# A change to a kernel

A Trainium2 kernel in Tile for eight cores. Each change is traced through the code before it is run; then its result is given, and at the end why.

## The inputs

From the reference program:

~~~python
D_MODEL = 1024
BATCH = 1
SEQ = 256
DEPTH = 2
N_META = 16
CHUNK = 128
PAD = CHUNK
ROPE_THETA = 10000.0
EPS = 1e-6
LB_FLOOR = 1e-30
RET_HEADS = 4
RET_DK = 128
RET_DV = 256
HG_HEADS = 8
HG_DK = 128
HG_DV = 128
DA_HEADS = 8
DA_DH = 64
DA_DV = 2 * DA_DH
N_BRANCH = 3
BRANCH_WIDTH = 1024
D_FF = 2816
CONV_W = 3
Q_BLOCK = 128
MASK_VALUE = -1e30
RET_QK_W = RET_HEADS * RET_DK
RET_V_W = RET_HEADS * RET_DV
HG_K_W = HG_HEADS * HG_DK
HG_V_W = HG_HEADS * HG_DV
DA_QK_W = DA_HEADS * 2 * DA_DH
DA_V_W = DA_HEADS * DA_DV
IN_SPLITS = (RET_QK_W, RET_QK_W, RET_V_W, RET_V_W, HG_K_W, HG_K_W, HG_V_W, HG_V_W, DA_QK_W, DA_QK_W, DA_V_W, N_BRANCH * D_MODEL)
IN_WIDTH = sum(IN_SPLITS)
F32 = jnp.float32
kernel_name = 'hybrid_retention_hgrn2_diffattn_block'
_drawn_inputs = setup_float32
def setup_float32(seed: int = 0) -> dict:
    key = jax.random.key(0)
    ks = jax.random.split(key, 16)
    def nrm(k, shape, scale):
        return jax.random.normal(k, shape, F32) * scale
    return {
        'x': nrm(ks[0], (BATCH, SEQ, D_MODEL), 1.0),
        'meta': nrm(ks[1], (N_META, D_MODEL), 1.0),
        'norm_mix_g': 1.0 + nrm(ks[2], (DEPTH, D_MODEL), 0.02),
        'w_in': nrm(ks[3], (DEPTH, D_MODEL, IN_WIDTH), D_MODEL ** -0.5),
        'w_branch': nrm(ks[4], (DEPTH, N_BRANCH, BRANCH_WIDTH, D_MODEL), BRANCH_WIDTH ** -0.5),
        'w_out': nrm(ks[5], (DEPTH, D_MODEL, D_MODEL), D_MODEL ** -0.5),
        'hg_lb': nrm(ks[6], (DEPTH, HG_K_W), 0.1),
        'da_lambda': nrm(ks[7], (DEPTH, 4, DA_DH), 0.1),
        'da_subln_g': 1.0 + nrm(ks[8], (DEPTH, DA_DV), 0.02),
        'norm_ffn_g': 1.0 + nrm(ks[9], (DEPTH, D_MODEL), 0.02),
        'w_ffn_in': nrm(ks[10], (DEPTH, D_MODEL, 2 * D_FF), D_MODEL ** -0.5),
        'ffn_conv_w': nrm(ks[11], (DEPTH, CONV_W, 2 * D_FF), CONV_W ** -0.5),
        'ffn_conv_b': nrm(ks[12], (DEPTH, 2 * D_FF), 0.01),
        'w_ffn_out': nrm(ks[13], (DEPTH, D_FF, D_MODEL), D_FF ** -0.5),
        'norm_final_g': 1.0 + nrm(ks[14], (D_MODEL,), 0.02),
    }
def setup_float32(seed=0):
    import zlib
    import numpy as np
    out = dict(_drawn_inputs(seed))
    spreads = {}
    factors = {'da_subln_g': 4.753,
     'norm_ffn_g': 2.723,
     'ffn_conv_b': 5.683,
     'norm_final_g': 8.311,
     'hg_lb': 8.0}
    for name, (base, spread) in spreads.items():
        noise = np.random.default_rng([zlib.crc32(name.encode()), seed]).standard_normal(out[name].shape)
        drawn = base * np.exp(spread * noise) if base else spread * noise
        out[name] = __import__('jax').numpy.asarray(drawn.astype(out[name].dtype))
    for name, factor in factors.items():
        out[name] = (out[name] * factor).astype(out[name].dtype)
    return out
def setup_inputs():
    return {k: jnp.asarray(v).astype(jnp.bfloat16) for k, v in setup_float32(0).items()}
~~~

## The kernel

This version passes the check below. Parts that the changes do not touch are left out, as marked.

~~~python
import contextlib
import math
import numpy as np
import concourse.bass as bass
from concourse import mybir
T = 272
T0 = 14
DEPTH = 4
TOL = 150
BIAS = {"hg": 0, "da": 1500, "re": 3000, "rqk": 0}
NM = 16
TILES = [(0, 128), (128, 128), (256, 16)]
LEV = [1, 2, 4, 8, 16, 32, 64, 128, 256]
AX = ("core_a", "core_b", "hbm")
BF = mybir.dt.bfloat16
F32 = mybir.dt.float32
AF = mybir.ActivationFunctionType
OP = mybir.AluOpType
AXL = mybir.AxisListType
def input_shard_spec():
    return {
        "w_branch": (None, None, None, AX),
        "w_out": (None, None, AX),
        "w_ffn_out": (None, None, AX),
        "hg_lb": (None, AX),
    }
def _constants():
# ... lines 28 to 30 left out
    def rope(d):
        inv = 10000.0 ** (-np.arange(0, d, 2, dtype=np.float64) / d)
        ang = inv[:, None] * t[None, :]
        c, s = np.cos(ang), np.sin(ang)
        n = 128 // d
        return (
            np.concatenate([c, c] * n, 0),
            np.concatenate([s, s] * n, 0),
        )
    c1, s1 = rope(128)
    c2, s2 = rope(64)
# ... lines 42 to 50 left out
    hm = np.tile(m, (4, 1, 1)).astype(bf)
# ... lines 52 to 54 left out
        c0 = 0
# ... lines 56 to 64 left out
    def __init__(self, rec, kind, shape, dt, name):
        self.rec, self.kind, self.shape, self.dt, self.name = rec, kind, shape, dt, name
        self.real = None
        self.log = []
        self.uses = 0
        self.slot = None
    def __getitem__(self, idx):
        return View(self, (("idx", idx),), _box(self.shape, idx))
class View:
    def __init__(self, buf, chain, box):
        self.buf, self.chain, self.box = buf, chain, box
    def __getitem__(self, idx):
        return View(self.buf, self.chain + (("idx", idx),), self.box)
    def _m(self, name, *a, **k):
        return View(self.buf, self.chain + ((name, a, k),), self.box)
    def rearrange(self, *a, **k):
        return self._m("rearrange", *a, **k)
    def unsqueeze(self, *a, **k):
        return self._m("unsqueeze", *a, **k)
    def broadcast_to(self, *a, **k):
        return self._m("broadcast_to", *a, **k)
    def real(self):
        x = self.buf.real
        for c in self.chain:
            x = x[c[1]] if c[0] == "idx" else getattr(x, c[0])(*c[1], **c[2])
        return x
# ... lines 91 to 103 left out
def _hit(a, b):
    return all(x[0] < y[1] and y[0] < x[1] for x, y in zip(a, b))
def _res(x):
    return x.real() if isinstance(x, View) else x
class Dyn(View):
    def __init__(self, base, fn):
        super().__init__(base.buf, base.chain, base.box)
        self.fn = fn
    def real(self):
        return self.fn()
def _tile(a, kw):
    up = lambda n: 32 if n <= 32 else 64 if n <= 64 else 128
    k = kw.get("rhs", a[1] if len(a) > 1 else None)
    size = lambda v: v.box[0][1] - v.box[0][0]
    return (up(size(k)), up(size(a[0])))
class Op:
    __slots__ = ("alts", "preds", "succs", "bufs", "prio", "fin", "n", "lat", "bias", "dma", "pre", "pace", "send", "post", "tile")
LAT = {("PE", "S"): 197, ("PE", "V"): 197, ("S", "S"): 143, ("S", "V"): 142, ("V", "V"): 127, ("V", "S"): 128,
       ("S", "G"): 170, ("V", "G"): 155, ("PE", "PE"): 0}
WR = ("out", "accum_out")
class Rec:
    def __init__(self, engines, cap, filler):
        self.eng, self.cap, self.filler = engines, cap, filler
        self.ops, self.group = [], None
        self.slots = {}
    def buf(self, kind, shape, dt, name):
        return Buf(self, kind, list(shape), dt, name)
    def op(self, alts, reads, writes, lat=130, bias=0):
        o = Op()
        o.dma, o.pre, o.pace, o.send, o.tile = 0, 0, False, False, None
        o.alts, o.preds, o.succs, o.bufs, o.n, o.lat, o.bias = alts, set(), [], set(), len(self.ops), lat, bias
# ... lines 135 to 149 left out
        return o
    def dma_op(self, eng, run, reads, writes, cost, bias, issue=420, pre=650, post=1000, paced=False):
        o = self.op([(eng, issue, run)], reads, writes, lat=pre + cost + post, bias=bias)
        o.post = post
        o.dma, o.pre, o.pace = cost, pre, paced
        return o
    def _split(self, a, kw):
        r, w = [], []
        for i, x in enumerate(a):
            (w if i == 0 else r).append(x)
        for k, x in kw.items():
            (w if k in WR else r).append(x)
        return r, w
# ... lines 163 to 175 left out
    def _issue(self, nme, meth, a, kw):
# ... lines 177 to 187 left out
        return getattr(e, meth)(*a2, **k2)
    def begin(self):
        self.group = []
    def end(self):
        g, self.group = self.group, None
        r, w, c = [], [], 0
        for spec, meth, a, kw, cost in g:
            r1, w1 = self._split(a, kw)
            r += r1
            w += w1
            c += cost
        def run():
            for spec, meth, a, kw, cost in g:
                i = self._issue(spec, meth, a, kw)
            return i
        o = self.op([(g[0][0], c, run)], r, w)
        l = [_tile(x[2], x[3]) for x in g]
        o.tile = (l[0], l[-1], sum(x != y for x, y in zip(l, l[1:])))
# ... lines 206 to 218 left out
        slot, uses, fin = {}, {}, {}
        dma, end = 0.0, 0.0
# ... lines 221 to 224 left out
        held, loads, tile = {}, [], [(128, 128)]
        cols = {}
        def rate(t):
            k = int((t + 1774) // 3413)
            if cols.get(k - 1, 0) < 3060:
                return 0.833
            return 0.513 if cols.get(k - 2, 0) >= 3060 else 0.42
        def spend(t, c):
            k = int((t + 1774) // 3413)
            cols[k] = cols.get(k, 0) + c
# ... lines 235 to 339 left out
        for o, e, fn, nf, slots, after in plan:
# ... lines 341 to 350 left out
def kernel(tc, ins, outs):
# ... lines 352 to 361 left out
    with contextlib.ExitStack() as es:
# ... lines 363 to 370 left out
        NPS, NTF, NTB = 7, 12, 13
        fil = pp.tile([128, 512], F32, name="fil")
        fil_src = cp.tile([128, T], BF, name="fil_src")
        def filler(n):
            for _ in range(n):
                nc.tensor.matmul(fil[:, 0:128], lhsT=fil_src[:, 0:128], rhs=fil_src[:, 0:128], start=True, stop=True)
        R = Rec({"PE": nc.tensor, "V": nc.vector, "S": nc.scalar, "G": nc.gpsimd, "SY": nc.sync},
                {"ps": NPS, "tf": NTF, "tb": NTB}, filler)
        def alloc(kind, i):
            if kind == "ps":
                t = pp.tile([128, 512], F32, name=f"ps{i}")
                return {F32: t, BF: t[:].bitcast(BF)}
            return cp.tile([128, T], F32 if kind == "tf" else BF, name=f"{kind}{i}")
        def D(shape, dt, name):
            b = R.buf(None, shape, dt, name)
            b.real = cp.tile(list(shape), dt, name=name)
            return b
        def tf():
            return R.buf("tf", (128, T), F32, "tf")
        def tb():
            return R.buf("tb", (128, T), BF, "tb")
        def ps(dt=F32):
            return R.buf("ps", (128, 512 if dt == F32 else 1024), dt, "ps")
        def tt(out, a, b, op, n=T, fast=False, eng="V"):
            c = (70 + (0.52 if fast else 1.04) * n, 90 + 2.1 * n)
            R(eng, "tensor_tensor", out=out, in0=a, in1=b, op=op, cost=tuple(c[0] if x == "V" else c[1] for x in eng.split("|")))
        def ts(out, a, s1, op0, s2=None, op1=None, n=T, eng="V"):
            ap_ = isinstance(s1, View)
            cv = 70 + 60 * ap_ + (1.04 if a.buf.kind == "ps" else 0.52 if a.buf.dt == F32 else 0.26) * n
            kw = dict(out=out, in0=a, scalar1=s1, scalar2=s2, op0=op0)
            if op1 is not None:
                kw["op1"] = op1
            R(eng, "tensor_scalar", cost=tuple(cv if x == "V" else 120 + 2.7 * n for x in eng.split("|")), **kw)
        def stt(out, a, s, b, op0, op1, n=T):
            R("V", "scalar_tensor_tensor", out=out, in0=a, scalar=s, in1=b, op0=op0, op1=op1, cost=80 + 1.04 * n)
        def act(out, a, f, n=T, **kw):
            c = (52 if a.buf.kind == "ps" else 93) + 0.833 * n + sum(93 if isinstance(v, View) else 0 for v in kw.values())
            R("S", "activation", out, a, f, cost=c, **kw)
        def copy(out, a, n=T, eng="V|S"):
            R(eng, "copy", out=out, in_=a, cost=tuple(70 + 1.04 * n if x == "V" else 52 + 0.833 * n for x in eng.split("|")))
        def mm(out, lhsT, rhs, start, stop, n=T, least=26, **kw):
            R("PE", "matmul", out, lhsT=lhsT, rhs=rhs, start=start, stop=stop, skip_group_check=True,
              cost=0.5 * max(n, least), **kw)
        def tr(out, a, idn, n=128):
            R("PE", "transpose", out, a, idn, cost=0.5 * max(n, 16))
        def memset(x, v, eng="V", n=T):
            R(eng, "memset", x, v, cost=60 + 0.5 * n)
        def dma(out, src, cost=1500, eng="SY", bias=0, paced=False, after=None):
            def run():
                return R.eng[eng].dma_start(out=_res(out), in_=_res(src() if callable(src) else src))
            R.dma_op(eng, run, [src, after], [out], cost, bias, issue=1000 if eng == "G" else 420, paced=paced)
# ... lines 422 to 425 left out
        mats = D((128, 4, 128), BF, "mats")
        sm = D((8, 128), BF, "sm")
        cs = D((128, 4, T), BF, "cs")
        hm = D((128, 6, 32), BF, "hm")
# ... lines 430 to 434 left out
        ident, causal = mats[:, 0, :], mats[:, 3, :]
# ... lines 436 to 450 left out
        def load_pid():
            nonlocal pid
            pid = nc.sync.partition_id()
# ... lines 454 to 459 left out
        def aselect(out, src, op, fill):
            R("G", "affine_select", out=out, in_=src, pattern=[[-1, 128]], compare_op=op, fill=fill, base=0, channel_multiplier=1,
              cost=240)
            R.ops[-1].bias = 60000 if op == OP.is_equal else 30000
# ... lines 464 to 476 left out
        wbuf = {}
        for nm in ("hgf", "hgq", "daq", "dak", "rqk", "hgg", "reg", "mg0", "mg1", "mg2"):
            wbuf[nm] = D((128, 8, 128), BF, f"w_{nm}")
        wbuf["v"] = D((128, 8, 384), BF, "w_v")
        wbuf["f"] = D((128, 2, 8, 352), BF, "w_f")
        W = [dict(wbuf) for _ in range(2)]
# ... lines 483 to 486 left out
        def load_win(l):
            wi = ins["w_in"][l]
            def piece(dst, off):
                for a in ((0, 8),) if l == 0 else ((0, 4), (4, 8)):
                    dma(dst[:, a[0]:a[1]], lambda a=a: wi[128 * a[0]:128 * a[1], bass.ds(off(), 128)].rearrange("(k p) n -> p k n", p=128),
                        182 * (a[1] - a[0]), paced=l == 1)
            base = {"hgf": 4096, "hgq": 3072, "daq": 7168, "dak": 8192, "hgg": 6144, "reg": 2048,
                    "mg0": 10240, "mg1": 11264, "mg2": 12288}
            for nm in ("hgf", "hgq", "daq", "dak"):
                piece(W[l][nm][:], lambda b=base[nm]: pid * 128 + b)
            wv = W[l]["v"]
            piece(wv[:, :, 0:128], lambda: pid * 128 + 5120)
            piece(wv[:, :, 128:256], lambda: pid * 128 + 9216)
            piece(wv[:, :, 256:384], lambda: pid * 128 + 1024)
            piece(W[l]["rqk"][:], lambda: (pid % 2) * 512 + (pid // 2) * 128)
            for nm in ("hgg", "reg", "mg0", "mg1", "mg2"):
                piece(W[l][nm][:], lambda b=base[nm]: pid * 128 + b)
        def load_rest(l):
            for n in (1, 2, 0):
                dma(W[l]["b"][:, n], ins["w_branch"][l, n].rearrange("(p k) n -> p k n", k=8), 800, paced=True)
            dma(W[l]["o"][:, :], ins["w_out"][l].rearrange("(p k) n -> p k n", k=8), 800, paced=True)
            src = ins["w_ffn_out"][l].rearrange("(r c) n -> c r n", c=352)
            for i, n in ((0, 128), (1, 128), (2, 96)):
                for a in ((0, 4), (4, 8)):
                    dma(W[l]["2"][0:n, i, a[0]:a[1]], src[128 * i:128 * i + n, a[0]:a[1]], 182 * (a[1] - a[0]) * n // 128, paced=True)
        def load_wf(l):
            for h in range(2):
                for a in (0, 4):
                    dma(W[l]["f"][:, h, a:a + 4], lambda h=h, a=a: ins["w_ffn_in"][l, 128 * a:128 * a + 512, bass.ds(pid * 352 + 2816 * h, 352)].rearrange(
                        "(k p) n -> p k n", p=128), 1100, paced=True)
        load_win(0)
        dma(cs[:], cs_d[:, :, :], 850)
        dma(hm[:], hm_d[:, :, :], 270)
        dma(lamt[:].rearrange("p l a d -> p (l a d)"), ins["da_lambda"][:, :, :].flatten().rearrange("(p f) -> p f", p=1), 10, "G")
        dma(dec[:], lambda: dec_d[bass.ds(pid // 2, 1)].rearrange("a p q -> (a p) q"), 400)
# ... lines 522 to 524 left out
        for h in range(2):
            dma(cvr[h * 6:h * 6 + 6, 0:352],
                lambda h=h: ins["ffn_conv_w"][:, :, bass.ds(pid * 352 + 2816 * h, 352)].rearrange("l j n -> (l j) n"), 50)
            dma(cvr[12 + h * 2:14 + h * 2, 0:352], lambda h=h: ins["ffn_conv_b"][:, bass.ds(pid * 352 + 2816 * h, 352)], 50)
        load_rest(0)
        load_wf(0)
        ones_f = D((128, T), F32, "ones_f")
        memset(ones_f[:], 1.0)
        epsb = D((128, 1), F32, "epsb")
        memset(epsb[:], 1e-6)
        vt = [D((128, 384), BF, f"vt{j}") for j in range(3)]
        ret_at = D((128, 432), BF, "ret_at")
        wt = D((128, 432), BF, "wt")
        hD = D((128, 3, 128), BF, "hD")
        hO = D((128, 160), BF, "hO")
        q0, q1 = D((128, T), BF, "q0"), D((128, T), BF, "q1")
        q2 = D((128, 48), BF, "q2")
        ub = [D((128, 2 + T), BF, f"u{i}") for i in range(6)]
        for tl in (vt[2], ret_at, wt, hD, q0, q1, q2):
            memset(tl[:], 0.0, "G", 512)
        for u in ub:
            memset(u[:, 0:2], 0.0, "G", 2)
        smT = D((128, 8), F32, "smT")
        p = ps(BF)
        tr(p[:, 0:8], sm[:, :], mats[0:8, 0, 0:8], 8)
        R.ops[-1].bias = 50000
        copy(smT[:], p[:, 0:8], 8)
        D_Hg = D((128, 8, T), BF, "Hg")
        D_r, D_r2, D_rc = D((128, T), F32, "rstd"), D((128, T), F32, "rstd2"), D((128, 2), F32, "rcol")
        F = D((128, 9, T), BF, "F")
        rs = D((128, 2, 2), F32, "rs")
        sk = [F[:, 4 * i:4 * i + 4].rearrange("p a b -> p (a b)") for i in range(3 - 1)] + [F[:, 8]]
        mk = D((128, 16), F32, "mk")
        rq = D((128, 1), F32, "rq")
        R("V", "tensor_reduce", out=mk[:], in_=ident.rearrange("p (t a) -> p t a", a=8), axis=AXL.X, op=OP.add, cost=210)
        for i, xt in enumerate((x0, x1)):
            act(sk[i][:, 0:1024], xt[:], AF.Square, 1024, accum_out=rs[:, i, 0:1])
        act(sk[2][:, 0:128], xq[:], AF.Square, 128, accum_out=rq[:])
        for xt, (o, n) in zip((x0, x1, x2), TILES):
            for hf in range(2):
                p = ps(BF)
                R.begin()
                for k in range(4):
                    kk = 4 * hf + k
                    tr(p[:, 128 * k:128 * k + n], xt[0:n, 128 * kk:128 * kk + 128], mats[0:n, 0, 0:n], n)
                R.end()
                if o == 128 and hf == 1:
                    for k in range(4):
                        act(D_Hg[:, 4 + k, o:o + n], p[:, 128 * k:128 * k + n], AF.Copy, n, scale=smT[:, 4 + k:5 + k])
                    continue
                tt(D_Hg[:, 4 * hf:4 * hf + 4, o:o + n], p[:, 0:512].rearrange("p (k t) -> p k t", k=4)[:, :, 0:n],
                   smT[:, 4 * hf:4 * hf + 4].unsqueeze(2).broadcast_to([128, 4, n]), OP.mult, 4 * n)
        act(rs[:, :, 1], rs[:, :, 0], AF.Ln, 2, scale=1.0 / 1024, bias=epsb[:])
        act(D_rc[:], rs[:, :, 1], AF.Exp, 2, scale=-0.5)
        pr, dr = ps(), tf()
        for j in range(2):
            act(dr[:, 128 * j:128 * j + 128], ident, AF.Copy, 128, scale=D_rc[:, j:j + 1])
        R.begin()
        for j in range(2):
            mm(pr[:, 128 * j:128 * j + 128], ones_f[:, 0:128], dr[:, 128 * j:128 * j + 128], True, True, 512)
        R.end()
        copy(D_r[:, 0:256], pr[:, 0:256], 256)
        pr2, dr2 = ps(), tf()
        ts(dr2[:, 0:16], mk[:], rq[:], OP.mult, n=16)
        mm(pr2[:, 0:16], ones_f[:, 0:128], dr2[:, 0:16], True, True, 100)
        act(dr2[:, 16:32], pr2[:, 0:16], AF.Ln, 16, scale=1.0 / 1024, bias=epsb[:])
        act(D_r[:, 256:272], dr2[:, 16:32], AF.Exp, 16, scale=-0.5)
        p = ps(BF)
        R.begin()
        for xt, (o, n) in zip((x0, x1, x2), TILES):
            tr(p[:, o:o + n], Dyn(xt[0:n, :], lambda xt=xt, n=n: xt.real[0:n, :].rearrange("p (k d) -> p k d", k=8)[:, bass.ds(po_reg, 1), :].rearrange(
                "p a d -> p (a d)")), mats[0:n, 0, 0:n], n)
        R.end()
        copy(hown[:], p[:, 0:T])
        smT2 = D((128, 16), F32, "smT2")
        p = ps(BF)
        tr(p[:, 0:16], sm2[:, :], mats[0:16, 0, 0:16])
        copy(smT2[:], p[:, 0:16], 16)
        cz, sel2 = D((48, 16), F32, "cz"), D((48, 16), F32, "sel2")
        memset(cz[:], 0.0, "V", 16)
        memset(sel2[:], 0.0, "V", 16)
        for a in (0, 32):
            copy(cz[a:a + 16, :], mats[a:a + 16, 3, a:a + 16], 16, "V")
            copy(sel2[a:a + 16, :], mats[a:a + 16, 0, a:a + 16], 16, "V")
        lbc = D((128, 2, 3), F32, "lbc")
        for i, v in enumerate((1e-30, 1.0, -1.0)):
            memset(lbc[:, 0, i:i + 1], v, "V", 1)
        lt = D((128, 4), F32, "lt")
        tt(lt[:, 0:1], smT2[:, 1:2], smT2[:, 0:1], OP.subtract, 1)
        ts(lt[:, 0:1], lt[:, 0:1], -43.0, OP.max, n=1)
        act(lt[:, 1:2], lt[:, 0:1], AF.Exp, 1, scale=-1.0)
        ts(lt[:, 1:2], lt[:, 1:2], 1.0, OP.add, n=1)
        R("V", "reciprocal", out=lt[:, 2:3], in_=lt[:, 1:2], cost=70)
        ts(lbc[:, 1, 0:1], lt[:, 2:3], 1e-30, OP.max, n=1)
        ts(lbc[:, 1, 1:2], lt[:, 2:3], -1.0, OP.mult, 1.0, OP.add, n=1)
        ts(lbc[:, 1, 2:3], lt[:, 2:3], 1.0, OP.mult, -1.0, OP.add, n=1)
        lami = [0.8 - 0.6 * math.exp(-0.3 * l) for l in range(2)]
        lp = D((1, 2, 2, 64), F32, "lp")
        tt(lp[:], lamt[:, :, 0:4:2, :], lamt[:, :, 1:4:2, :], OP.mult, 256)
        ls, nl1 = D((1, 4), F32, "ls"), D((1, 2), F32, "nl1")
        R("V", "tensor_reduce", out=ls[:], in_=lp[:].rearrange("p a b c -> p (a b) c"), axis=AXL.X, op=OP.add, cost=340)
        act(ls[:], ls[:], AF.Exp, 4)
        nlam, sub = D((128, 2), F32, "nlam"), D((128, 2), F32, "sub")
        for l in range(2):
            stt(nl1[:, l:l + 1], ls[:, 2 * l + 1:2 * l + 2], -lami[l], ls[:, 2 * l:2 * l + 1], OP.add, OP.subtract, 1)
            ts(sub[:, l:l + 1], smT2[:, 2 + l:3 + l], 1.0 - lami[l], OP.mult, n=1)
        p = ps()
        mm(p[:, 0:2], ones_f[0:1, 0:128], nl1[:], True, True, 100)
        copy(nlam[:], p[:, 0:2], 2, "V")
        cvT = D((128, 3, 16), F32, "cvT")
        p = ps(BF)
        R.begin()
        for i in range(3):
            tr(p[:, 16 * i:16 * i + 16], cvr[:, 128 * i:128 * i + 128], mats[0:16, 0, 0:16], 16)
        R.end()
        copy(cvT[:].rearrange("p a b -> p (a b)"), p[:, 0:48], 48)
        dg = [D((128, 6, 3, 128), BF, f"dg{l}") for l in range(2)]
        def build_diag(l):
            for h in range(2):
                for i in range(3):
                    for j in range(3):
                        c = h * 6 + l * 3 + j
                        ts(dg[l][:, h * 3 + i, j, :], ident, cvT[:, i, c:c + 1], OP.mult, n=128, eng="V|G")
        coll = es.enter_context(tc.collective(replica_groups=groups, shared_outs=shared, sems=26))
        sem_it = iter(coll.sems)
        def bcast(dst, src, pat="R p f -> S p R f", cost=1547, bias=0, crit=True, **sizes):
            def run():
                sem = next(sem_it)
                inc = coll.remote_dma_broadcast_einops(_res(dst), _res(src), remote_sem=sem, repeat=pat,
                                                       sizes=sizes or None)
                coll.wait_inc(sem, inc, acquire=[_res(dst)])
            R.dma_op("G", run, [src], [dst], cost, bias, issue=60, pre=300, post=200).send = crit
        PERM = "R (a b) f -> S (R a) b f"
        def send_row(src, dst, c0=0):
            q_, pss = tb(), ps()
            tn = T - c0
            act(q_[:, c0:], src[:, c0:T], AF.Square, tn)
            mm(pss[0:1, c0:T], ones_bf[:, 0:1], q_[:, c0:], True, True, tn)
            row = rows[row_it[0] % 2]
            row_it[0] += 1
            copy(row[:, c0:], pss[0:1, c0:T], tn)
            bcast(dst[:, c0:], row[:, c0:], "R p f -> S (R p) f", 60, crit=dst is not Gs)
        def gather_ln(G_, lhs, width, c0=0):
            pr, ln = ps(), tf()
            mm(pr[:, c0:T], lhs, G_[:, c0:], True, True, T - c0)
            act(ln[:, c0:], pr[:, c0:T], AF.Ln, T - c0, scale=1.0 / width, bias=epsb[:])
            return ln
        def rcol(r):
            pc = ps()
            R.begin()
            for j, (o, n) in enumerate(TILES[:2]):
                mm(pc[0:n, j:j + 1], r[0:1, o:o + n], ones_f[0:1, 0:1], True, True, 100)
            R.end()
            copy(D_rc[:, 0:2], pc[:, 0:2], 2)
            return D_rc
        def proj(w, H, c0=0):
            p = ps()
            for hf in range(2):
                R.begin()
                for k in range(4 * hf, 4 * hf + 4):
                    mm(p[:, c0:T], w[:, k, :], H[:, k, c0:], k == 0, k == 7, T - c0)
                R.end()
            return p
        def nlsig(x, c0=0):
            e, L = tf(), tf()
            act(e[:, c0:], x[:, c0:T], AF.Exp, T - c0, scale=-1.0)
            act(L[:, c0:], e[:, c0:], AF.Ln, T - c0, bias=1.0)
            return L
        kf, hq = D((128, T), BF, "kf"), D((128, T), BF, "hq")
        csr = D((128, 4, T), BF, "csr")
        kd = D((128, T), BF, "kd")
        D_sq = F
        pm_, pc_ = D((128, 2, 6, 32), F32, "pm_"), D((128, 2, 32), F32, "pc_")
        pm2 = D((16, 5, 16), F32, "pm2")
        o_hg, o_da, o_re = (D((128, T), BF, f"o{i}") for i in range(3))
        P = [D((128, 2, 256), BF, f"P{j}") for j in range(2)]
        dgm = [D((128, 2, 128), BF, f"dgm{j}") for j in range(2)]
        sml = [[D((128, 2), F32, f"sml{j}{i}") for i in range(3)] for j in range(2)]
        s2, P2, dg2 = D((48, T), F32, "s2"), D((48, T), BF, "P2"), D((48, 16), BF, "dg2")
        nm2, sl2, ri2 = (D((48, 1), F32, f"s2{i}") for i in range(3))
        qkx = D((128, T), BF, "qkx")
        rows = [D((1, T), BF, f"row{i}") for i in range(2)]
        row_it = [0]
        sgb = [D((128, T), BF, f"mg{n}_s") for n in range(3)]
        yb, h1b, h1, h2b, h2 = D((128, T), BF, "yb"), D((128, T), BF, "h1b"), D((128, T), F32, "h1"), D((128, T), BF, "h2b"), D((128, T), F32, "h2")
        ab = [D((128, T), BF, f"a{i}") for i in range(3)]
        hg_ = D((128, T), F32, "hg_")
        hft = D((128, 2, 130), BF, "hft")
        hlo = D((128, T), BF, "hlo")
        wcol = [0, 272, 416]
        for l in range(2):
            w = W[l]
            c0 = T0 * l
            tn = T - c0
            xs = int(1547 * tn / T)
            if l == 0:
                Hg, r, rc = D_Hg, D_r, D_rc
            else:
                Hg, r = Gh, D_r
                act(r[:], gather_ln(Gq2, ones_bf[0:8, :], 1024)[:], AF.Exp, scale=-0.5)
                rc = rcol(r)
            p = proj(w["hgf"], Hg)
            fl = tf()
            tt(fl[:], p[:, :T], r[:], OP.mult)
            ts(fl[:], fl[:], -43.0, OP.max)
            L = nlsig(fl[:])
            sig, lf, cb = tf(), tf(), tf()
            act(sig[:], L[:], AF.Exp, scale=-1.0)
            act(lf[:], sig[:], AF.Ln, scale=lbc[:, l, 1:2], bias=lbc[:, l, 0:1])
            ts(kf[:], sig[:], lbc[:, l, 2:3], OP.mult, lbc[:, l, 1:2], OP.add)
            R("V", "tensor_tensor_scan", out=cb[:], data0=ones_f[:], data1=lf[:], initial=0.0, op0=OP.mult, op1=OP.add, cost=620)
            p = proj(w["hgq"], Hg)
            tt(hq[:], p[:, :T], r[:], OP.mult)
            for i in (2, 3, 0, 1):
                tt(csr[:, i], cs[:, i], r[:], OP.mult, eng="V|G")
            def roped(wname, pm, ti, outs_):
                p = proj(w[wname], Hg)
                qb = tb()
                copy(qb[:], p[:, :T])
                p2 = ps()
                mm(p2[:, :T], mats[:, pm, :], qb[:], True, True)
                t1, t2 = tb(), tb()
                tt(t1[:], qb[:], csr[:, ti], OP.mult, fast=True, eng="V|G")
                tt(t2[:], p2[:, :T], csr[:, ti + 1], OP.mult)
                for dst, lo, hi, a, b in outs_:
                    tt(dst, t1[lo:hi, a:b], t2[lo:hi, a:b], OP.add, n=b - a, fast=True)
            roped("daq", 2, 2, [(q0[0:64, :], 0, 64, 0, T), (q1[64:128, :], 64, 128, 0, T),
                                (q2[0:64, 0:16], 0, 64, 256, T), (q2[64:128, 32:48], 64, 128, 256, T)])
            roped("dak", 2, 2, [(kd[:], 0, 128, 0, T)])
            for j, (o, n) in enumerate(TILES[:2]):
                p = ps()
                for hf in range(4):
                    R.begin()
                    for k in range(2 * hf, 2 * hf + 2):
                        mm(p[0:n, 0:384], Hg[:, k, o:o + n], w["v"][:, k, :], k == 0, k == 7, 384)
                    R.end()
                act(vt[j][0:n, :], p[0:n, 0:384], AF.Copy, 384, scale=rc[0:n, j:j + 1])
            p = ps()
            R.begin()
            for c in range(3):
                for k in range(8):
                    mm(p[:, 16 * c:16 * c + 16], w["v"][:, k, 128 * c:128 * c + 128], Hg[:, k, 256:272], k == 0, k == 7, 16, least=50)
            R.end()
            v2 = tb()
            tt(v2[:, 0:48].rearrange("p (c t) -> p c t", c=3), p[:, 0:48].rearrange("p (c t) -> p c t", c=3),
               r[:, 256:272].unsqueeze(1).broadcast_to([128, 3, 16]), OP.mult, 48)
            p = ps(BF)
            R.begin()
            for c in range(3):
                tr(p[0:16, 128 * c:128 * c + 128], v2[:, 16 * c:16 * c + 16], ident)
            R.end()
            copy(vt[2][0:16, :], p[0:16, 0:384], 384)
            for li, m in enumerate(LEV):
                Dm, E = tf(), tb()
                if m <= 64:
                    nb = T // (2 * m)
                    full = nb * 2 * m
                    def sp(x):
                        return x.rearrange("p (b h m) -> p b h m", h=2, m=m)
                    cv, dv = sp(cb[:, 0:full]), sp(Dm[:, 0:full])
                    mid = cv[:, :, 0, m - 1:m].broadcast_to([128, nb, m])
                    tt(dv[:, :, 1, :], cv[:, :, 1, :], mid, OP.subtract, full // 2, eng="V|G")
                    tt(dv[:, :, 0, :], mid, cv[:, :, 0, :], OP.subtract, full // 2, eng="V|G")
                else:
                    full = min(2 * m, T)
                    ts(Dm[:, m:full], cb[:, m:full], cb[:, m - 1:m], OP.subtract, n=full - m)
                    ts(Dm[:, 0:m], cb[:, 0:m], cb[:, m - 1:m], OP.subtract, -1.0, OP.mult, n=m)
                act(E[:, 0:full], Dm[:, 0:full], AF.Exp, full)
                if m <= 64:
                    ev, fv, kv, qv = sp(E[:, 0:full]), sp(F[:, li, 0:full]), sp(kf[:, 0:full]), sp(hq[:, 0:full])
                    tt(fv[:, :, 0, :], ev[:, :, 0, :], kv[:, :, 0, :], OP.mult, full // 2, m > 1, "V|G")
                    tt(fv[:, :, 1, :], ev[:, :, 1, :], qv[:, :, 1, :], OP.mult, full // 2, m > 1, "V|G")
                else:
                    tt(F[:, li, 0:m], E[:, 0:m], kf[:, 0:m], OP.mult, m, True, "V|G")
                    tt(F[:, li, m:full], E[:, m:full], hq[:, m:full], OP.mult, full - m, True, "V|G")
            pd = ps()
            for v in range(6):
                def pick(a, b):
                    return (kf[:, a:b], hq[:, a:b]) if v == 0 else (F[:, v - 1, a:b], F[:, v - 1, a:b])
                R.begin()
                for j in range(2):
                    for g in range(4):
                        o = 128 * j + 32 * g
                        lt_, rt_ = pick(o, o + 32)
                        c = (j * 6 + v) * 32
                        mm(pd[32 * g:32 * g + 32, c:c + 32], lt_, rt_, True, True, 12, least=12, tile_position=(0, 32 * g))
                if v < 5:
                    lt_, rt_ = pick(256, 272)
                    mm(pd[0:16, 384 + 16 * v:400 + 16 * v], lt_, rt_, True, True, 12, least=12)
                R.end()
            tt(pm_[:], pd[:, 0:384].rearrange("p (j v q) -> p j v q", j=2, v=6),
               hm[:].unsqueeze(1).broadcast_to([128, 2, 6, 32]), OP.mult, 384)
            R("V", "tensor_reduce", out=pc_[:], in_=pm_[:].rearrange("p j v q -> p j q v"), axis=AXL.X, op=OP.add, cost=470)
            for g in range(4):
                copy(hD[32 * g:32 * g + 32, 0:2, 32 * g:32 * g + 32], pc_[32 * g:32 * g + 32], 64)
            tt(pm2[:], pd[0:16, 384:464].rearrange("p (v q) -> p v q", v=5), hm[0:16, 0:5, 0:16], OP.mult, 80)
            R("V", "tensor_reduce", out=hD[0:16, 2, 0:16], in_=pm2[:].rearrange("p v q -> p q v"), axis=AXL.X, op=OP.add, cost=150)
            po = ps()
            R.begin()
            for a in (0, 64, 128, 192):
                b = a % 128
                mm(po[b:b + 32, a + 32:a + 64], F[:, 5, a:a + 32], F[:, 5, a + 32:a + 64], True, True, 32, tile_position=(0, b))
            R.end()
            R.begin()
            for o in (0, 128):
                mm(po[0:64, o + 64:o + 128], F[:, 6, o:o + 64], F[:, 6, o + 64:o + 128], True, True, 64)
            R.end()
            R.begin()
            mm(po[:, 256:384], F[:, 7, 0:128], F[:, 7, 128:256], True, True, 128)
            mm(po[:, 384:400], F[:, 8, 0:128], F[:, 8, 256:272], True, True, 16)
            mm(po[:, 400:416], F[:, 8, 128:256], F[:, 8, 256:272], True, True, 16)
            R.end()
            pov = po[:, 0:256].rearrange("p (j q) -> p j q", j=2)
            copy(hD[0:64, 0:2, 64:128], pov[0:64, :, 64:128], 128)
            copy(hD[0:32, 0:2, 32:64], pov[0:32, :, 32:64], 64)
            copy(hD[64:96, 0:2, 96:128], pov[64:96, :, 96:128], 64)
            copy(hO[:], po[:, 256:416], 160)
            oh = ps()
            R.begin()
            for j, (o, n) in enumerate(TILES):
                mm(oh[:, o:o + n], vt[j][:, 0:128], hD[:, j, 0:n], j == 0, False, n)
            mm(oh[:, 128:272], vt[0][:, 0:128], hO[:, 0:144], False, False, 144)
            mm(oh[:, 256:272], vt[1][:, 0:128], hO[:, 144:160], False, True, 16)
            R.end()
            def sumsq(srcs):
                pss = ps()
                for i, s_ in enumerate(srcs):
                    q_ = tb()
                    act(q_[:], s_, AF.Square)
                    mm(pss[:, :T], ones_bf[:], q_[:], i == 0, i == len(srcs) - 1)
                ln = tf()
                act(ln[:], pss[:, :T], AF.Ln, scale=1.0 / (128 * len(srcs)), bias=epsb[:])
                return ln
            def gate(wname):
                p = proj(w[wname], Hg, c0)
                g_, gc = tb(), tb()
                tt(g_[:, c0:], p[:, c0:T], r[:, c0:], OP.mult, tn)
                ts(gc[:, c0:], g_[:, c0:], -43.0, OP.max, n=tn)
                return g_, nlsig(gc[:], c0)
            def gated(src, ln, gl, dst):
                ln, src, dst = (v[:, c0:T] for v in (ln, src, dst))
                g_, L = gl
                s_ = tb()
                L2 = tf()
                stt(L2[:, c0:T], ln, 0.5, L[:, c0:T], OP.mult, OP.add, tn)
                act(s_[:, c0:T], L2[:, c0:T], AF.Exp, tn, scale=-1.0)
                s3 = tb()
                tt(s3[:, c0:T], s_[:, c0:T], g_[:, c0:T], OP.mult, tn, fast=True)
                tt(dst, src, s3[:, c0:T], OP.mult, tn)
            ghg = gate("hgg")
            lnh = sumsq([oh[:, :T]])
            gated(oh, lnh, ghg, o_hg)
            bcast(Go[1][:, :, c0:], o_hg[:, c0:], PERM, cost=xs, crit=False, bias=BIAS["hg"], b=8)
            pw = ps()
            for j, (o, n) in enumerate(TILES):
                kn = o + n
                p = ps()
                if j < 2:
                    R.begin()
                    for m, qz in enumerate((q0, q1)):
                        mm(p[:, 256 * m:256 * m + kn], qz[:, o:o + n], kd[:, 0:kn], m == 0, False, kn)
                        mm(p[:, 256 * m + o:256 * m + kn], ident, causal, False, m == 1, 128)
                    R.end()
                    sv = p[:].rearrange("p (m k) -> p m k", m=2)[:, :, 0:kn]
                    nmx, sl, ri = sml[j]
                    R("V", "tensor_reduce", out=nmx[:], in_=sv, axis=AXL.X, op=OP.max, negate=True, cost=80 + 2.08 * kn)
                    ts(nmx[:], nmx[:], 0.125, OP.mult, n=2)
                    for m in range(2):
                        act(P[j][:, m, 0:kn], sv[:, m, :], AF.Exp, kn, bias=nmx[:, m:m + 1], scale=0.125, accum_out=sl[:, m:m + 1])
                    R("V", "reciprocal", out=ri[:], in_=sl[:], cost=80)
                    tt(ri[:, 1:2], ri[:, 1:2], nlam[:, l:l + 1], OP.mult, 1)
                    for m in range(2):
                        ts(dgm[j][:, m], ident, ri[:, m:m + 1], OP.mult, n=128)
                    R.begin()
                    for kb in range(j + 1):
                        c = wcol[kb] + o - TILES[kb][0]
                        for m in range(2):
                            mm(pw[:, c:c + 128], P[j][:, m, 128 * kb:128 * kb + 128], dgm[j][:, m], m == 0, m == 1, 128)
                    R.end()
                else:
                    mm(p[0:48, 0:T], q2[:], kd[:], True, True)
                    copy(s2[:, 0:256], p[0:48, 0:256], 256)
                    tt(s2[:, 256:272], p[0:48, 256:272], cz[:], OP.add, 16)
                    R("V", "tensor_reduce", out=nm2[:], in_=s2[:], axis=AXL.X, op=OP.max, negate=True, cost=350)
                    ts(nm2[:], nm2[:], 0.125, OP.mult, n=1)
                    act(P2[:], s2[:], AF.Exp, bias=nm2[:], scale=0.125, accum_out=sl2[:])
                    R("V", "reciprocal", out=ri2[:], in_=sl2[:], cost=80)
                    tt(ri2[32:48], ri2[32:48], nlam[32:48, l:l + 1], OP.mult, 1)
                    ts(dg2[:], sel2[:], ri2[:], OP.mult, n=16)
                    R.begin()
                    for kb, (ko, kn_) in enumerate(TILES):
                        c = wcol[kb] + o - ko
                        mm(pw[0:kn_, c:c + 16], P2[:, ko:ko + kn_], dg2[:], True, True, 16)
                    R.end()
            copy(wt[:, 0:272], pw[:, 0:272])
            copy(wt[:, 272:416], pw[:, 272:416], 144)
            copy(wt[0:16, 416:432], pw[0:16, 416:432], 16)
            def av(vcol, A):
                po_ = ps()
                R.begin()
                for j, (o, n) in enumerate(TILES):
                    mm(po_[:, o:T], vt[j][:, vcol:vcol + 128], A[:, wcol[j]:wcol[j] + T - o], j == 0, j == 2, T - o)
                R.end()
                return po_
            od = av(128, wt)
            lnd = sumsq([od[:, :T]])
            sd = tf()
            act(sd[:], lnd[:], AF.Exp, scale=-0.5)
            stt(o_da[:], od[:, :T], sub[:, l:l + 1], sd[:], OP.mult, OP.mult)
            bcast(Go[2][:, :, c0:], o_da[:, c0:], PERM, cost=xs, crit=False, bias=BIAS["da"], b=8)
            roped("rqk", 1, 0, [(qkx[:], 0, 128, 0, T)])
            bcast(Gr[:], qkx[:], crit=False, bias=BIAS["rqk"])
            psr = ps()
            R.begin()
            for j, (o, n) in enumerate(TILES):
                mm(psr[0:n, wcol[j]:wcol[j] + T - o], Dyn(Gr[:], lambda o=o, n=n: Gr.real[:, bass.ds(pk, 1), o:o + n].rearrange("p a t -> p (a t)")),
                   Dyn(Gr[:], lambda o=o: Gr.real[:, bass.ds(pq, 1), o:T].rearrange("p a t -> p (a t)")), True, True, T - o)
            R.end()
            tt(ret_at[:, 0:416], psr[:, 0:416], dec[:, 0:416], OP.mult, 416)
            tt(ret_at[0:16, 416:432], psr[0:16, 416:432], dec[0:16, 416:432], OP.mult, 16)
            or0 = av(256, ret_at)
            send_row(or0, Gs)
            lnr_ = gather_ln(Gs, sel[:], 256)
            grg = gate("reg")
            gated(or0, lnr_, grg, o_re)
            bcast(Go[0][:, :, c0:], o_re[:, c0:], PERM, cost=xs, crit=False, bias=BIAS["re"], b=8)
            for n in range(3):
                _, L = gate(f"mg{n}")
                act(sgb[n][:, c0:], L[:, c0:], AF.Exp, tn, scale=-1.0)
            if l == 0:
                load_win(1)
                load_rest(1)
            ys = []
            for n in (0, 2, 1):
                p = ps()
                R.begin()
                for k in range(8):
                    mm(p[:, c0:T], w["b"][:, n, k, :], Go[n][:, k, c0:], k == 0, k == 7, tn)
                R.end()
                y_ = tf()
                tt(y_[:, c0:], p[:, c0:T], sgb[n][:, c0:], OP.mult, tn)
                ys.append(y_)
            y2 = tf()
            tt(y2[:, c0:], ys[0][:, c0:], ys[1][:, c0:], OP.add, tn, eng="V|G")
            tt(yb[:, c0:], y2[:, c0:], ys[2][:, c0:], OP.add, tn)
            bcast(Gy[:, :, c0:], yb[:, c0:], PERM, cost=xs, b=8)
            p = ps()
            for hf in range(2):
                R.begin()
                for k in range(4 * hf, 4 * hf + 4):
                    mm(p[:, c0:T], w["o"][:, k, :], Gy[:, k, c0:], k == 0, k == 7, tn)
                R.end()
            hprev = hown if l == 0 else h2
            ts(hg_[:], hprev[:], smT2[:, 4 + l:5 + l], OP.mult)
            stt(h1b[:, c0:], p[:, c0:T], smT2[:, 4 + l:5 + l], hg_[:, c0:], OP.mult, OP.add, tn)
            bcast(Gh1[:, :, c0:], h1b[:, c0:], cost=xs)
            tt(h1[:, c0:], p[:, c0:T], hprev[:, c0:], OP.add, tn)
            send_row(h1, Gq1, c0)
            if l == 0:
                build_diag(0)
                build_diag(1)
            Hf, rf = Gh1, D_r2
            act(rf[:, c0:], gather_ln(Gq1, ones_bf[0:8, :], 1024, c0)[:, c0:], AF.Exp, tn, scale=-0.5)
            for i, n in ((0, 128), (1, 128), (2, 96)):
                cps = []
                for h in range(2):
                    p = ps()
                    for hf in range(2):
                        R.begin()
                        for k in range(4 * hf, 4 * hf + 4):
                            mm(p[0:n, c0:T], w["f"][:, h, k, 128 * i:128 * i + n], Hf[:, k, c0:], k == 0, k == 7, tn)
                        R.end()
                    u = ub[h * 3 + i]
                    tt(u[0:n, 2 + c0:2 + T], p[0:n, c0:T], rf[0:n, c0:], OP.mult, tn)
                    pc = ps()
                    c1 = c0 + 2 * l
                    R.begin()
                    for j in range(3):
                        mm(pc[0:n, c1:T], dg[l][0:n, h * 3 + i, j, 0:n], u[0:n, c1 + j:T + j], j == 0, j == 2, T - c1)
# ... lines 1004 to 1053 left out
                R("V", "tensor_reduce", out=ss[:, :, 0:1], in_=Gf[:, :, :, 128:129].rearrange("p r j c -> p j c r"), axis=AXL.X,
                  op=OP.add, cost=90)
# ... lines 1056 to 1067 left out
        def pace(inst, after):
            tc.add_manual_dep(inst.ins, after.ins.name,
                              mybir.DependencyInfo(mybir.DependencyClass.Sync, mybir.DependencyReason.DATA), reason="pace")
        plan, end, sends = R.plan()
# ... lines 1072 to 1080 left out
~~~

## The check

Each version is built for the chip and then run in the instruction-level simulator with its race detector on. The run must end, and the outputs must be finite and agree with the reference within bounds. A version can fail by a data race, a semaphore race, a deadlock, NaN or inf, wrong values, a read of memory that it has not written, or a refusal by the build. The simulator fills memory that was never written with NaN and refuses most reads of bytes that still belong to an earlier tile. Tile gives a tile its slot at its first write; tiles of one tag take their slots in the order in which the code first writes them, while other ready work may be reordered; a deadlock over slots is found when the kernel is built. The race detector takes semaphore waits and drains, with what follows from them, as order. Queue order serves between TensorE's matmuls and transposes, except in the row-tile case below; on another engine it does not order a compute instruction's write after an earlier compute instruction's read, whatever the distance. It also counts as data races, when nothing orders them, two engines on one PSUM bank and 32-partition quadrant, reads included; two matmuls from different row tiles of one tiling mode into one bank and quadrant; and two Pool instructions in which different Q7 cores both read or both write the same 16 partitions, the cores being counted from each operand's start partition. A wait on an engine's compute instruction covers its earlier compute instructions. Most reads of SBUF or PSUM bytes last written under another tensor's name are refused, padding included.

## Change 1, to the kernel above

~~~diff
--- before.py
+++ after.py
@@ -537,7 +537,7 @@
         wt = D((128, 432), BF, "wt")
         hD = D((128, 3, 128), BF, "hD")
         hO = D((128, 160), BF, "hO")
-        q0, q1 = D((128, T), BF, "q0"), D((128, T), BF, "q1")
+        qd, q0, q1 = (D((128, T), BF, n) for n in ("qd", "q0", "q1"))
         q2 = D((128, 48), BF, "q2")
         ub = [D((128, 2 + T), BF, f"u{i}") for i in range(6)]
         for tl in (vt[2], ret_at, wt, hD, q0, q1, q2):
@@ -600,11 +600,11 @@
         p = ps(BF)
         tr(p[:, 0:16], sm2[:, :], mats[0:16, 0, 0:16])
         copy(smT2[:], p[:, 0:16], 16)
-        cz, sel2 = D((48, 16), F32, "cz"), D((48, 16), F32, "sel2")
-        memset(cz[:], 0.0, "V", 16)
+        cz, sel2 = D((128, 48), BF, "cz"), D((48, 16), F32, "sel2")
+        memset(cz[:], 0.0, "V", 48)
         memset(sel2[:], 0.0, "V", 16)
         for a in (0, 32):
-            copy(cz[a:a + 16, :], mats[a:a + 16, 3, a:a + 16], 16, "V")
+            copy(cz[0:16, a:a + 16], mats[0:16, 0, 0:16], 16, "V")
             copy(sel2[a:a + 16, :], mats[a:a + 16, 0, a:a + 16], 16, "V")
         lbc = D((128, 2, 3), F32, "lbc")
         for i, v in enumerate((1e-30, 1.0, -1.0)):
@@ -691,16 +691,16 @@
             act(L[:, c0:], e[:, c0:], AF.Ln, T - c0, bias=1.0)
             return L
         kf, hq = D((128, T), BF, "kf"), D((128, T), BF, "hq")
-        csr = D((128, 4, T), BF, "csr")
         kd = D((128, T), BF, "kd")
         D_sq = F
-        pm_, pc_ = D((128, 2, 6, 32), F32, "pm_"), D((128, 2, 32), F32, "pc_")
-        pm2 = D((16, 5, 16), F32, "pm2")
+        pm_ = D((128, 2, 6, 32), BF, "pm_")
+        pm2 = D((128, 5, 16), BF, "pm2")
+        memset(pm2[:], 0.0, "G", 80)
         o_hg, o_da, o_re = (D((128, T), BF, f"o{i}") for i in range(3))
         P = [D((128, 2, 256), BF, f"P{j}") for j in range(2)]
         dgm = [D((128, 2, 128), BF, f"dgm{j}") for j in range(2)]
         sml = [[D((128, 2), F32, f"sml{j}{i}") for i in range(3)] for j in range(2)]
-        s2, P2, dg2 = D((48, T), F32, "s2"), D((48, T), BF, "P2"), D((48, 16), BF, "dg2")
+        P2, dg2 = D((48, T), BF, "P2"), D((48, 16), BF, "dg2")
         nm2, sl2, ri2 = (D((48, 1), F32, f"s2{i}") for i in range(3))
         qkx = D((128, T), BF, "qkx")
         rows = [D((1, T), BF, f"row{i}") for i in range(2)]
@@ -735,22 +735,21 @@
             R("V", "tensor_tensor_scan", out=cb[:], data0=ones_f[:], data1=lf[:], initial=0.0, op0=OP.mult, op1=OP.add, cost=620)
             p = proj(w["hgq"], Hg)
             tt(hq[:], p[:, :T], r[:], OP.mult)
-            for i in (2, 3, 0, 1):
-                tt(csr[:, i], cs[:, i], r[:], OP.mult, eng="V|G")
-            def roped(wname, pm, ti, outs_):
+            def roped(wname, pm, ti, dst):
                 p = proj(w[wname], Hg)
                 qb = tb()
                 copy(qb[:], p[:, :T])
+                t1, t2 = tb(), tb()
+                tt(t1[:], qb[:], cs[:, ti], OP.mult, fast=True, eng="V|G")
+                tt(t2[:], qb[:], cs[:, ti + 1], OP.mult, fast=True, eng="V|G")
                 p2 = ps()
-                mm(p2[:, :T], mats[:, pm, :], qb[:], True, True)
-                t1, t2 = tb(), tb()
-                tt(t1[:], qb[:], csr[:, ti], OP.mult, fast=True, eng="V|G")
-                tt(t2[:], p2[:, :T], csr[:, ti + 1], OP.mult)
-                for dst, lo, hi, a, b in outs_:
-                    tt(dst, t1[lo:hi, a:b], t2[lo:hi, a:b], OP.add, n=b - a, fast=True)
-            roped("daq", 2, 2, [(q0[0:64, :], 0, 64, 0, T), (q1[64:128, :], 64, 128, 0, T),
-                                (q2[0:64, 0:16], 0, 64, 256, T), (q2[64:128, 32:48], 64, 128, 256, T)])
-            roped("dak", 2, 2, [(kd[:], 0, 128, 0, T)])
+                mm(p2[:, :T], ident, t1[:], True, False)
+                mm(p2[:, :T], mats[:, pm, :], t2[:], False, True)
+                tt(dst, p2[:, :T], r[:], OP.mult)
+            roped("daq", 2, 2, qd[:])
+            for dst, lo, o, n in ((q0[0:64, :], 0, 0, T), (q1[64:128, :], 64, 0, T), (q2[0:64, 0:16], 0, 256, 16), (q2[64:128, 32:48], 64, 256, 16)):
+                R("V|S|G", "copy", out=dst, in_=qd[lo:lo + 64, o:o + n], cost=(70 + 0.26 * n, 93 + 0.833 * n, 120 + 2.1 * n))
+            roped("dak", 2, 2, kd[:])
             for j, (o, n) in enumerate(TILES[:2]):
                 p = ps()
                 for hf in range(4):
@@ -814,11 +813,18 @@
                 R.end()
             tt(pm_[:], pd[:, 0:384].rearrange("p (j v q) -> p j v q", j=2, v=6),
                hm[:].unsqueeze(1).broadcast_to([128, 2, 6, 32]), OP.mult, 384)
-            R("V", "tensor_reduce", out=pc_[:], in_=pm_[:].rearrange("p j v q -> p j q v"), axis=AXL.X, op=OP.add, cost=470)
+            tt(pm2[0:16], pd[0:16, 384:464].rearrange("p (v q) -> p v q", v=5), hm[0:16, 0:5, 0:16], OP.mult, 80)
+            pz = ps()
+            R.begin()
+            for v in range(6):
+                mm(pz[:, 0:64].rearrange("p (j q) -> p j q", j=2), ident, pm_[:, :, v, :], v == 0, v == 5, 64)
+            for v in range(5):
+                mm(pz[:, 64:80], ident, pm2[:, v, :], v == 0, v == 4, 16)
+            R.end()
+            pzv = pz[:, 0:64].rearrange("p (j q) -> p j q", j=2)
             for g in range(4):
-                copy(hD[32 * g:32 * g + 32, 0:2, 32 * g:32 * g + 32], pc_[32 * g:32 * g + 32], 64)
-            tt(pm2[:], pd[0:16, 384:464].rearrange("p (v q) -> p v q", v=5), hm[0:16, 0:5, 0:16], OP.mult, 80)
-            R("V", "tensor_reduce", out=hD[0:16, 2, 0:16], in_=pm2[:].rearrange("p v q -> p q v"), axis=AXL.X, op=OP.add, cost=150)
+                copy(hD[32 * g:32 * g + 32, 0:2, 32 * g:32 * g + 32], pzv[32 * g:32 * g + 32], 64)
+            copy(hD[0:16, 2, 0:16], pz[0:16, 64:80], 16)
             po = ps()
             R.begin()
             for a in (0, 64, 128, 192):
@@ -859,7 +865,7 @@
                 p = proj(w[wname], Hg, c0)
                 g_, gc = tb(), tb()
                 tt(g_[:, c0:], p[:, c0:T], r[:, c0:], OP.mult, tn)
-                ts(gc[:, c0:], g_[:, c0:], -43.0, OP.max, n=tn)
+                ts(gc[:, c0:], g_[:, c0:], -43.0, OP.max, n=tn, eng="V|G")
                 return g_, nlsig(gc[:], c0)
             def gated(src, ln, gl, dst):
                 ln, src, dst = (v[:, c0:T] for v in (ln, src, dst))
@@ -902,12 +908,14 @@
                             mm(pw[:, c:c + 128], P[j][:, m, 128 * kb:128 * kb + 128], dgm[j][:, m], m == 0, m == 1, 128)
                     R.end()
                 else:
-                    mm(p[0:48, 0:T], q2[:], kd[:], True, True)
-                    copy(s2[:, 0:256], p[0:48, 0:256], 256)
-                    tt(s2[:, 256:272], p[0:48, 256:272], cz[:], OP.add, 16)
-                    R("V", "tensor_reduce", out=nm2[:], in_=s2[:], axis=AXL.X, op=OP.max, negate=True, cost=350)
+                    R.begin()
+                    mm(p[0:48, 0:T], q2[:], kd[:], True, False)
+                    mm(p[0:48, 256:272], cz[:], causal[:, 0:16], False, True, 16)
+                    R.end()
+                    s2 = p[0:48, 0:T]
+                    R("V", "tensor_reduce", out=nm2[:], in_=s2, axis=AXL.X, op=OP.max, negate=True, cost=360)
                     ts(nm2[:], nm2[:], 0.125, OP.mult, n=1)
-                    act(P2[:], s2[:], AF.Exp, bias=nm2[:], scale=0.125, accum_out=sl2[:])
+                    act(P2[:], s2, AF.Exp, bias=nm2[:], scale=0.125, accum_out=sl2[:])
                     R("V", "reciprocal", out=ri2[:], in_=sl2[:], cost=80)
                     tt(ri2[32:48], ri2[32:48], nlam[32:48, l:l + 1], OP.mult, 1)
                     ts(dg2[:], sel2[:], ri2[:], OP.mult, n=16)
@@ -932,7 +940,7 @@
             act(sd[:], lnd[:], AF.Exp, scale=-0.5)
             stt(o_da[:], od[:, :T], sub[:, l:l + 1], sd[:], OP.mult, OP.mult)
             bcast(Go[2][:, :, c0:], o_da[:, c0:], PERM, cost=xs, crit=False, bias=BIAS["da"], b=8)
-            roped("rqk", 1, 0, [(qkx[:], 0, 128, 0, T)])
+            roped("rqk", 1, 0, qkx[:])
             bcast(Gr[:], qkx[:], crit=False, bias=BIAS["rqk"])
             psr = ps()
             R.begin()
~~~

### Trace

1. The hunks in order.
 - Adds `qd`, a (128, 272) BF buffer beside q0 and q1.
 - `cz` becomes (128, 48) BF, memset whole, then identity blocks at rows 0:16, columns 0:16 and 32:48.
 - Drops `csr` and `pc_`. `pm_` becomes BF. `pm2` becomes (128, 5, 16) BF with a G memset. Drops `s2`.
 - `roped` multiplies by `cs` first, sums two matmuls in `p2`, and scales by `r` last. `qd` is copied to q0, q1 and q2 on "V|S|G".
 - The reductions over v become identity matmuls into a new PSUM buffer `pz`; five copies take hD from it.
 - The `gc` clamp may run on G.
 - Attention tile j = 2 adds its mask by a matmul and reads scores from PSUM.
 - The rqk call follows the new signature.

2. Does the new rotary order compute the same thing? Old: `t1 = qb*(cos*r)`, `t2 = (M qb)*(sin*r)`, then a sum. New: `p2 = I t1 + M^T-form t2` with `t2 = qb*sin`, then times `r`. Moving sin inside the permutation needs sin equal on the two paired partitions. `rope` returns `np.concatenate([s, s] * n, 0)`: for d = 128 rows p and p+64 agree, and for d = 64 rows p and p+32 agree. The sign is then in `mats`, since the returned table has none; the assembly of `cs` in `_constants` and that of `mats` are partly left out. `r` depends only on the column: at l = 0 it comes from `ones_f` matmuls, at l = 1 from `ones_bf[0:8, :]`, so all 128 rows are equal and scaling commutes with the partition mix. The sum is now fp32 before one rounding. Values agree.

3. The accumulation in `p2`: `mm(p2[:, :T], ident, t1[:], True, False)` then `mm(p2[:, :T], mats[:, pm, :], t2[:], False, True)`. The first clears the bank's bits and sets columns 0..271; the second adds there. These are separate recorded operations, both writing p2, so the recorder and Tile see a write after a write, and the Trainium skill's PSUM page says matmuls complete in program order. Other matmuls in between go to other banks. One PSUM input, `p2`, goes to VectorE with `r` from SBUF: legal.

4. Who writes q0, q1, q2 and qd before use? `qd` is written in full by `tt(dst, p2, r)`. The copies write q0 rows 0:64, q1 rows 64:128, q2[0:64, 0:16] from columns 256:272, and q2[64:128, 32:48] likewise. These are exactly the old destinations; the zeros elsewhere come from the memsets and nothing disturbs them. Layer 1 rewrites qd after layer 0's copies through tracked dependencies.

5. Can a Pool copy at partition 64 race? Cores counted from start partition 64 are 0..3, while the memset of q1 from partition 0 uses cores 4..7 there, and both write q1[64:128]. The copy first waits on VectorE's write of qd, which waits on PE, which needs `t1` and `t2`. If either of those ran on G, PE's wait covers earlier G work, memset included. If both ran on V, the order rests on Tile's own edge for the q1 write after write, which it tracks by access history. The plan's engine choice is left out, so this stays a residual risk, not a shown fault. Between layers the same cores write. The two reads of qd[64:128] both start at 64, so the same cores read.

6. Is "copy" available on G? The cost tuple (V, S, G) matches the spec order. Mapping of the method is in `_issue`, partly left out; no guess is made. GpSimd reads only qd, an SBUF buffer, so the PSUM rule is kept.

7. The `pz` sums. First loop, v = 0: start clears the bank, writes columns 0:64; v = 1..5 add; rhs `pm_[:, :, v, :]` is [128, 2, 32], output [128, 2, 32]. Second loop, v = 0: start clears all bits of the bank but not data, so columns 0:64 keep their finished sums; columns 64:80 are written, then v = 1..4 add on set bits. No open group is damaged. K is 128 and M is 128 throughout, one row tile.

8. Does the full-height rhs `pm2[:, v, :]` touch unwritten bytes? `memset(pm2[:], 0.0, "G", 80)` fills all 128 partitions before `tt(pm2[0:16], ...)`, and rows 16..127 stay zero. `pm_` is written whole. Rounding products to bf16 ahead of the sum matters only if several masks overlap; with hm selecting one variant per position the sum is one term, and hD is bf16 anyway. The mask contents are partly left out.

9. Copies from `pz`: g = 0 and `hD[0:16, 2, 0:16]` both read quadrant 0 and may land on V and S. Tile serializes two engines in one bank of one tensor, so the collision closes. Shapes: [32, 2, 32] on both sides, and [16, 16].

10. Tile j = 2 mask. out[a+i, k] = sum over p of cz[p, a+i]·causal[p, k] = causal[i, k] for a = 0, 32; columns 16:32 of cz are zero and the causal entries finite, so rows 16..31 get zero. The old cz took diagonal blocks of the same Toeplitz mask, so values match. First matmul start over 0:272, second adds at 256:272 where the bits are set; both have K = 128 and M = 48. Rows 16..31 give P2 = 1, nulled by zero `sel2`. Exp reads PSUM after VectorE's reduction supplies `nm2`, so those reads are ordered. All of `cz` is memset before the identity copies.

11. PSUM slots: `pz` is one more passing user of the seven; pd can be freed after pm_ and pm2, before pz's copies end. No chain holds pz while needing po. SBUF shrinks: csr alone frees 2176 bytes against qd's 544. `gc` on G reads an SBUF tile.

12. Weighing: no certain fault was found. The riskiest new access is the Pool write of q1[64:128] after the memset; the qd dependency through PE, with Tile's write tracking on q1, is what closes it. The copy mapping on G is the other unseen point. The forecast is that the version passes.

Verdict before the run: it passes the check (chance of passing: 77 in 100).

### Result

The version passed the check.

## Why change 1 passed

A near version deadlocked:

~~~text
concourse.bass_interp.DeadlockException: Deadlock detected!
Tile q2_165 (needed by I-349, InstMemset from kernel.py::188) is waiting for a slot of tag 'q2' (without tag= or offset=, a tile's tag is its name) of pool 'const' (bufs=1); all of that tag's slots are held by q2_164.
If the tiles on a line above must be live at the same time, raise bufs= for their tag or give some of them another tag.
Core 0, ins I-356, InstDMACopy from kernel.py::420 deadlocked waiting for instruction I-349, InstMemset from kernel.py::188 to start in instruction I-356
[cut]
~~~

From that version to this one:

~~~diff
--- before.py
+++ after.py
@@ -538,5 +538,5 @@
         hD = D((128, 3, 128), BF, "hD")
         hO = D((128, 160), BF, "hO")
-        qd, q0, q1 = (D((128, T), BF, f"q{i}") for i in range(3))
+        qd, q0, q1 = (D((128, T), BF, n) for n in ("qd", "q0", "q1"))
         q2 = D((128, 48), BF, "q2")
         ub = [D((128, 2 + T), BF, f"u{i}") for i in range(6)]
~~~

The place most easily broken is a tile's name. `D` passes its third argument straight to `cp.tile(list(shape), dt, name=name)`, and the near version's message states the rule: without tag= or offset=, a tile's tag is its name, and pool 'const' has bufs=1. Two tiles of one name therefore share a single slot.

In the near version `f"q{i}" for i in range(3)` named its tiles q0, q1 and q2, bound to the variables `qd`, `q0` and `q1`. The next line, `q2 = D((128, 48), BF, "q2")`, uses the third name again. In the memset loop `(vt[2], ret_at, wt, hD, q0, q1, q2)` the variable `q1` is recorded just before `q2`; by the message, `q1` (likely q2_164) takes the slot first. The memset I-349 of q2_165 then waits for it. `q1` and `q2` are both used in the two layers, so the slot cannot be given up before the memset. The build finds the cycle and no program results.

The passing version writes `for n in ("qd", "q0", "q1")`, so each of the four tiles has its own tag and slot. The kernel before the change was protected the same way, by the distinct names "q0", "q1" and "q2".

On a chip. No chip run of this version is shown, and a pass in the simulator leaves that open.

The trace in hindsight. The forecast was right, but its reasons missed the place shown by the near version: step 1 records only "Adds `qd`, a (128, 272) BF buffer beside q0 and q1", and no step compares the name strings or asks which tag they give. Step 12 instead ranked the Pool write of `q1[64:128]` as the riskiest access.

Recounted: csr is 4 × 272 × 2 = 2176 bytes and qd 544; partitions 64 to 127 from start 0 are cores 4 to 7, from start 64 cores 0 to 3.

Steps 2, 5, 6 and 8 leaned on left-out lines: `_constants`, the assembly of `mats`, the plan's engine choice and `_issue`. The result bears out steps 2 and 8 for this build in the simulator. Whether a copy ran on G is not shown, so the pass does not settle the Pool write of step 5 or the copy mapping on G of step 6.

To carry over. When a change adds a tile or generates tile names in a loop, list every resulting name string against the other tiles of a bufs=1 pool, since without tag= or offset= a tile's tag is its name, and two tiles of one tag that must be live at the same time deadlock the build when that tag has a single slot.
